# A change to a kernel

A Trainium2 kernel in raw Bass. Each change is traced through the code before it is run; then its result is given, and at the end why.

## The inputs

From the reference program:

~~~python
D_MODEL = 1024
BATCH = 1
SEQ = 128
DEPTH = 1
DEC_BATCH = 1
DEC_SEQ = 512
PAST_LEN = 128
GRID_W = 64
EPS = 1e-6
POOL_WIDTH = 256
POOL_GROUPS = 4
POOL_WINDOWS = (2, 4, 8, 16)
HYENA_WIDTH = 256
HYENA_BANDS = 16
HYENA_EMB = 1 + 2 * HYENA_BANDS
HYENA_FFN = 64
SCONV_WIDTH = 256
NA_HEADS = 8
NA_HEAD_DIM = 64
NA_WIDTH = NA_HEADS * NA_HEAD_DIM
NA_ROWS = 8
NA_COLS = 16
QBLK_COLS = 16
KBLK_COLS = 32
CTX_QBLK = 128
N_BRANCH = 4
IN_WIDTH = POOL_WIDTH + 3 * HYENA_WIDTH + 3 * SCONV_WIDTH + 3 * NA_WIDTH
MOE_GROUPS = 4
MOE_EXPERTS_PER_GROUP = 8
MOE_TOP_K = 2
MOE_D_FF = 256
kernel_name = 'hybrid_dit_step'
~~~

The reference program's inputs, by name, type and shape:

~~~text
x_prompt: float32 [1, 128, 1024]
x_sample: float32 [1, 512, 1024]
cache_k: float32 [1, 1, 128, 8, 64]
cache_v: float32 [1, 1, 128, 8, 64]
c: float32 [1, 1024]
c_ctx: float32 [1024]
w_ada: float32 [1, 1024, 6144]
b_ada: float32 [1, 6144]
norm_mix: float32 [1, 1024]
w_in: float32 [1, 1024, 3328]
w_gate: float32 [1, 1024, 4096]
b_gate: float32 [1, 4096]
pool_w: float32 [1, 4, 64, 64]
pool_scale: float32 [1, 256]
hyena_conv: float32 [1, 3, 768]
hyena_f1: float32 [1, 33, 64]
hyena_fb1: float32 [1, 64]
hyena_f2: float32 [1, 64, 64]
hyena_fb2: float32 [1, 64]
hyena_f3: float32 [1, 64, 256]
hyena_freq: float32 [1, 64]
hyena_decay: float32 [1, 256]
hyena_bias: float32 [1, 256]
sconv_w: float32 [1, 3, 256]
na_rpb: float32 [1, 8, 15, 31]
w_br_a: float32 [1, 256, 1024]
w_br_b: float32 [1, 256, 1024]
w_br_c: float32 [1, 256, 1024]
w_br_d: float32 [1, 512, 1024]
w_out: float32 [1, 1024, 1024]
norm_ffn: float32 [1, 1024]
w_route_group: float32 [1, 1024, 4]
b_route_group: float32 [1, 4]
w_route_exp: float32 [1, 4, 1024, 8]
b_route_exp: float32 [1, 4, 8]
w_e_gate: float32 [1, 4, 8, 1024, 256]
w_e_up: float32 [1, 4, 8, 1024, 256]
w_e_down: float32 [1, 4, 8, 256, 1024]
norm_final: float32 [1024]
~~~

## The kernel

This version passes the check below. Parts that the changes do not touch are left out, as marked.

~~~python
from contextlib import ExitStack
import numpy as np
import concourse.bass as bass
from concourse import mybir
F32 = mybir.dt.float32
U32 = mybir.dt.uint32
I32 = mybir.dt.int32
ALU = mybir.AluOpType
ACT = mybir.ActivationFunctionType
AX = mybir.AxisListType
P = 128
D = 1024
KD = D // P
TC, TL = 128, 512
T = TC + TL
NT = T // P
GRID_W = 64
HEADS, HD = 8, 64
NG, NE, FF = 4, 8, 256
EXPERTS = NG * NE
# ... lines 21 to 26 left out
WPAD = LPAD + TL + PAD
NBL, NBC = 3 * TL // 4, 3 * TC // 4
# ... lines 29 to 34 left out
TAB = 640
CHUNK = [[(64, 128, 1), (0, 64, 4)], [(0, 128, 1), (128, 128, 2)], [(0, 128, 2), (128, 128, 3)],
         [(0, 128, 3), (128, 64, 5)]]
CAP = 64
# ... lines 39 to 47 left out
_double, _single = list(range(WIDE)), list(range(WIDE, LONE))
# ... lines 49 to 53 left out
assert sorted(RANKS) == list(range(EXPERTS))
# ... lines 55 to 65 left out
CHUNKS = [256, 512, 768, 1024, 1280, 1536, 0, 1792, 2048, 2304, 2560, 2816, 3072]
V_CHUNKS = (11, 12)
CHUNK_OF = {at // P + i: c for c, at in enumerate(CHUNKS) if c < 11 for i in range(2)}
SLOT = {t: n % 8 for n, t in enumerate([2, 3, 4, 5, 6, 7, 8, 9, 10, 11, 12, 13, 0, 1])}
# ... lines 70 to 75 stand in the diff
    at, out = 0, {}
    for name, n in items:
        out[name] = (at, at + n)
        at += n
# ... lines 80 to 85 left out
CV = layout([("b_ada", 48), ("norm_mix", 8), ("b_gate", 32), ("norm_ffn", 8), ("pool_scale", 2),
# ... lines 87 to 90 left out
    def put(name, v):
        blob[:v.shape[0], CB[name][0]:CB[name][1]] = v
# ... lines 93 to 156 left out
HALVES = {3 * i + h: (4 + i, h) for i in range(8) for h in range(2)}
def make_steps():
    s = [("cond",), ("vec",), ("ada", 0)] + [("xT", t) for t in range(NT)]
    s += [("f1",), ("ada", 1), ("adaT", 0), ("ada", 2), ("adaT", 1), ("ada", 3), ("adaT", 2), ("adaT", 3)]
# ... lines 161 to 166 left out
    for b in range(len(BRANCHES)):
        for dj in range(KD):
            att = n < 4 * NT
            if att:
# ... lines 171 to 178 stand in the diff
            if n == 0:
                s += [("ckT",)]
            s += [("br", b, dj)]
            if att:
                s += [("O", n)]
            n += 1
            if (b, dj) == (3, 5):
                s += [("shift",)]
        if b == 2:
            s += [("rows",)]
    for t in range(NT):
        s += [("oa", t)]
# ... lines 191 to 196 left out
    s += [("route", NT - 1), ("early",), ("count",), ("pos", NT - 1), ("ids",), ("blocks",), ("perm",)]
    return s
STEPS = make_steps()
AT = {s: n for n, s in enumerate(STEPS)}
assert len(AT) == len(STEPS)
def loads_of(step):
    k = step[0]
    if k == "ada":
        return [("ada", step[1], h) for h in range(2)]
    if k in ("p", "pm", "pn"):
        return [("win", CHUNK_OF[step[1]])]
    if k == "v":
        return [("win", c) for c in V_CHUNKS]
    if k == "gate":
# ... lines 211 to 216 stand in the diff
        return [("branch", step[1], i) for i in range(BRANCHES[step[1]][2] // 2)]
    if k in ("oa", "ob"):
        return [("wout", i) for i in range(KD // 2)]
# ... lines 220 to 226 left out
LOADS = list(LAST.items())
PLACE, _used = {}, [[] for _ in range(RING + HELD)]
def is_held(name):
    return name[0] == "branch" or name[0:2] == ("ada", 3)
for _name, _last in LOADS:
# ... lines 232 to 234 left out
    _free = ("p", PAIRS[-1] + 1) if _name[0] == "branch" and _used[_slot][-1][0] == "ada" else None
# ... lines 236 to 240 left out
def build(nc, I, O):
    with ExitStack() as ctx:
        def sb(name, n, parts=P, dt=F32):
            return ctx.enter_context(nc.sbuf_tensor(name, [parts, n], dt))
        def sem(name):
            return ctx.enter_context(nc.semaphore(name))
        cb = sb("constants", CB["_"][1])
        colv = sb("colv", CV["_"][1])
        ada = sb("ada", 48 * 2)
# ... lines 250 to 259 left out
        RQ = sb("qkv_region", 12 * T)
        RP = sb("padded_region", 8 * WPAD)
        RD = sb("dft_region", 8 * NBL + 2 * NBC + 6 * TL + 2 * TC)
        RB = sb("bias_region", 1792)
        RH = sb("hyena_region", 8800)
        def c_(name, parts=P):
            return cb[0:parts, CB[name][0]:CB[name][1]]
        def v_(name):
            return colv[:, CV[name][0]:CV[name][1]]
# ... lines 269 to 278 left out
        x1 = RQ[:, 4 * T:12 * T].rearrange("p (t d) -> p t d", t=NT)
# ... lines 280 to 306 left out
        bias = [RB[:, TAB * h:TAB * (h + 1)] if h < 2 else RH[:, TAB * (h - 2):TAB * (h - 1)] for h in range(HEADS)]
# ... lines 308 to 317 left out
        gate = RP[:, 4 * T:6 * T].rearrange("p (i t) -> p i t", i=2)
# ... lines 319 to 328 left out
        rbias = RP[:, 288:324]
# ... lines 330 to 333 left out
        lg = RP[:, 324:504].rearrange("p (t n) -> p t n", t=NT)
        b0 = 504
        def take(n):
            nonlocal b0
            b0 += n
            return RP[:, b0 - n:b0]
# ... lines 340 to 360 left out
        early = RB[0:EXPERTS, 1640:1640 + 2 * CAP]
# ... lines 362 to 369 left out
        atplace = RP[:, 3 * D:3 * D + 2 * NT * 2 * CAP].rearrange("p (n j) -> p n j", j=2 * CAP)
        fin_n = RH[:, 2 * D:3 * D]
        held = RR[:, RING * SLOTF:(RING + HELD) * SLOTF]
        quarter = KD // 2 * HALF
        T4s = [RQ[:, 1152:1152 + quarter], RP[:, 2560:2560 + quarter]]
        Tx = [[(held[:, quarter * i:quarter * (i + 1)] if i < 3 else T4s[late]).rearrange("p (k t) -> p k t", k=KD // 2)
               for i in range(4)] for late in range(2)]
# ... lines 377 to 382 stand in the diff
            return [w[:, KD // 2 * k:KD // 2 * (k + 1), P * m:P * (m + 1)] for m in range(2) for k in range(2)]
        B11, B12, B21, B22 = [hT[:, KD // 2 * k:KD // 2 * (k + 1), HALF * h:HALF * (h + 1)] for k in range(2)
                              for h in range(2)]
        def tile_pieces(t, h):
            cells = TL - HALF
            if t < 14:
                row = pt[:, SLOT[t], :]
                if h:
                    return [(row[:, LPAD + TL - HALF:LPAD + TL], lambda x: x)]
                return [(row[:, CPAD:CPAD + TC], lambda x: x[:, 0:TC]),
                        (row[:, LPAD:LPAD + TL - HALF], lambda x: x[:, TC:HALF])]
# ... lines 394 to 396 left out
            r0, r1 = ((TL - HALF) // GRID_W, GR) if h else (0, (TL - HALF) // GRID_W)
            parts = [(0, (0, 4, QC))] if j < 4 else [(0, (0, 1, 8)), (448, (56, 1, 8)), (64, (8, 3, 16))]
            for at, (c, n, m) in parts:
                out.append((row[:, TC + at:TC + at + GR * n * m].rearrange("p (n r c) -> p r n c", n=n, r=GR)[:, r0:r1],
                            lambda x, c=c, n=n, m=m: x[:, (0 if h else TC):HALF].rearrange("p (r c) -> p r c", c=GRID_W)
# ... lines 402 to 410 left out
        psum_full = [sem(f"psum_full{i}") for i in range(4)]
        psum_free = [sem(f"psum_free{i}") for i in range(4)]
        ring_full = [sem(f"ring_full{i}") for i in range(RING + HELD)]
        blob_in, vecs_in, x_in, filt_in, dft_in, cache_in, bias01_in, pw_in, route_in, nfin_in = (
            sem(n) for n in ("blob_in", "vecs_in", "x_in", "filt_in", "dft_in", "cache_in", "bias01_in",
                             "pw_in", "route_in", "nfin_in"))
        shift_ready, shift_done = sem("router_shift_products"), sem("router_shift_done")
        rows_out, rows_in, list_init, list_out, places_done, perm_done = (
            sem(n) for n in ("rows_out", "rows_in", "list_init", "list_out", "places_done", "perm_done"))
        rpb_out, cond_in, ada_summed = sem("rpb_out"), sem("cond_in"), sem("modulation_summed")
        win_in, val_out, val_in = sem("window_in"), sem("values_out"), sem("values_in")
        h2_out = [sem(f"h2_out{i}") for i in range(2)]
        bias_in = [sem(f"bias_in{i}") for i in range(2)]
        x_again, kv_out, y_out = sem("x_again"), sem("kv_out"), sem("y_out")
        dve_own, act_own, pool_own = sem("dve_own"), sem("act_own"), sem("pool_own")
        (vec_done, scT_done, ssq_done, rms_done, xn_done, mod1_done, modulated, ident_in, rows_cleared, sin_in, sin_out, env_done, filt_done,
         abs_done, conv_done, u_done, hs_done, ysp_done, ya_pooled, yb_done, yc_done, padded_read, bias_ready01,
         bias_ready, exp_in, exp_out, merged_add, orow_done, mod_done, x1_done, ssq2_done, rms2_done,
         h2a_done, h2_done, gexp_in, gexp_out, mask_done, slots_done, flags_done, sel_done, list_ready) = (
            sem(n) for n in ("vec_done", "scT_done", "ssq_done", "rms_done", "xn_done", "mod1_done", "modulated", "ident_in", "rows_cleared", "sin_in",
# ... lines 431 to 435 left out
        def ps(step):
            return pair_ps[AT[step] % 4]
        def computed(eng, step):
            eng.wait_ge(psum_full[AT[step] % 4], AT[step] // 4 + 1)
        def drained(eng, step):
            eng.wait_ge(psum_free[AT[step] % 4], AT[step] // 4 + 1)
        def frees(ins, step):
            ins.then_inc(psum_free[AT[step] % 4], 1)
        def loaded(eng, name):
            slot, nth, _ = PLACE[name]
            eng.wait_ge(ring_full[slot], 16 * nth)
            return ring[slot]
        class Own:
            def __init__(self, eng, s):
                self.eng, self.s, self.n = eng, s, 0
            def put(self, ins):
                self.n += 1
                ins.then_inc(self.s, 1)
            def wait(self):
                self.eng.wait_ge(self.s, self.n)
            def link(self, ins):
                self.put(ins)
                self.wait()
        wsets = [(RA[:, 0:4096], RD[:, 0:D], RD[:, D:2 * D]), (RD[:, 2048:6144], RQ[:, 0:D], RQ[:, D:2 * D]),
# ... lines 460 to 470 left out
        xgT = [RP[:, 2 * D + HD2 * i:2 * D + HD2 * (i + 1)].rearrange("p (k h b) -> p k h b", k=4, h=2)
               for i in range(2)]
        yg = [RP[:, 3 * D + HD2 * i:3 * D + HD2 * (i + 1)] for i in range(BUFS)]
        w_full = [sem(f"expert_weights{i}") for i in range(SETS)]
        wd_full = [sem(f"expert_second_weights{i}") for i in range(SETS)]
        xg_full = [sem(f"gathered{i}") for i in range(BUFS)]
        y_sent = [sem(f"scattered{i}") for i in range(BUFS)]
        xT_full, xT_free, gu_full, gu_free, dn_full, dn_free, sil_done, ht_full, ht_free, ids_ready = (
            sem(n) for n in ("moe_x_turned", "moe_x_drained", "moe_up_full", "moe_up_free", "moe_down_full",
                             "moe_down_free", "moe_silu_done", "moe_hidden_turned", "moe_hidden_drained",
                             "expert_ids_ready"))
# ... lines 482 to 487 stand in the diff
        ov_w = sem("further_weights")
        MX, MG, MH, MD = ([pair_ps[n][:, HD2 * i:HD2 * (i + 1)] for i in range(2)] for n in range(4))
        fin_d = [RR[:, 2 * D * i:2 * D * (i + 1)].rearrange("p (s d) -> p s d", s=2) for i in range(NT)]
        fin_in = [sem(f"pair_rows_in{t}") for t in range(NT)]
        fin_first, fin_sum, fin_g2, fin_sq, fin_rms, fin_done = (
            sem(f"final_{n}") for n in ("first", "sum", "g2", "x2", "rms", "done"))
# ... lines 494 to 498 left out
        def _(sp):
            w_in, w_gate, w_out, w_ada = I["w_in"][0], I["w_gate"][0], I["w_out"][0], I["w_ada"][0]
            sp.dma_start(cb[:, 0:P], I["blob"][:, 0:P]).then_inc(ident_in, 16)
            sp.dma_start(cb[:, P:], I["blob"][:, P:]).then_inc(blob_in, 16)
            sp.dma_start(xrow[:, 0, :], I["x_prompt"][0]).then_inc(x_in, 16)
            sp.dma_start(xrow[:, 1:NT, :], I["x_sample"][0].rearrange("(t p) d -> p t d", p=P)).then_inc(x_in, 16)
            for name, _ in LOADS:
                at_slot, _, reader = PLACE[name]
                if reader:
                    computed(sp, reader)
                slot, landed = ring[at_slot], ring_full[at_slot]
                if name[0] in ("branch", "wout"):
                    src = w_out if name[0] == "wout" else [I["w_br_a"], I["w_br_c"], I["w_br_b"], I["w_br_d"]][name[1]][0]
                    at = 2 * P * name[-1]
                    sp.dma_start(slot.rearrange("p (k n) -> p k n", k=2),
                                 src[at:at + 2 * P, :].rearrange("(k p) n -> p k n", p=P)
                                 ).then_inc(landed, 16)
                else:
                    if name[0] == "ada":
                        src, at = w_ada, 512 * name[1] + CW_ * name[2]
                    elif name[0] == "win":
                        src, at = w_in, CHUNKS[name[1]]
                    else:
                        src, at = w_gate, D * BRANCHES[name[1]][1] + CW_ * name[2]
# ... lines 523 to 534 stand in the diff
            def load_one(dst, src, e, done):
                sp.dma_start(dst, src[e] if isinstance(e, int) else
                             src[bass.ds(e, 1)].rearrange("a p k n -> (a p) k n")).then_inc(done, 16)
            def load_up(e, s, done):
                load_one(wsets[s][0][:, 0], wg, e, done)
                load_one(wsets[s][0][:, 1], wu, e, done)
            def load_down(e, s, done):
                for f in range(2):
                    src = wd[e][:, f, :] if isinstance(e, int) else wd[bass.ds(e, 1)].rearrange("a p k n -> (a p) k n")[:, f, :]
                    sp.dma_start(wsets[s][2][f], src).then_inc(done, 16)
# ... lines 545 to 547 left out
            computed(sp, ("ob", NT - 1))
            for e in range(FIXED):
                load_expert(e, RANKS.index(e))
            computed(sp, ("route", NT - 1))
            sp.wait_ge(h2_done, NT)
            def expert_at(pos):
                return sp.value_load(expert_ids[0:1, pos:pos + 1].bitcast(I32), min_val=0, max_val=EXPERTS - 1)
            sp.wait_ge(ids_ready, 1)
# ... lines 556 to 559 left out
            for pos in range(SETS, EXPERTS):
                e = expert_at(pos)
                sp.wait_ge(gu_full, END[pos - SETS] + 1)
                load_up(e, pos % SETS, w_full[pos % SETS])
                if pos > SETS:
                    sp.wait_ge(dn_full, END[pos - 1 - SETS] + 1)
                    load_down(before, (pos - 1) % SETS, wd_full[(pos - 1) % SETS])
                before = e
            sp.wait_ge(dn_full, END[EXPERTS - 1 - SETS] + 1)
            load_down(before, (EXPERTS - 1) % SETS, wd_full[(EXPERTS - 1) % SETS])
            n = n_further(sp)
            sp.wait_ge(dn_full, NBLK)
            with sp.If(n > 0):
                with sp.Fori(0, n) as i:
                    sp.wait_ge(dn_full, NBLK + i)
                    e = sp.value_load(ovi[0:1, bass.ds(i, 1)].bitcast(I32), min_val=0, max_val=EXPERTS - 1)
                    load_up(e, 0, ov_w)
                    load_down(e, 0, ov_w)
            sp.wait_ge(scatters_done, 1)
            for t in range(NT):
                for s in range(2):
                    sp.dma_start(fin_d[t][:, s, :], out_d[s * T + t * P:s * T + (t + 1) * P, :]
                                 ).then_inc(fin_in[t], 16)
            for t in range(NT):
                sp.wait_ge(fin_done, t + 1)
                dst = O[0][0] if t == 0 else O[1][0][(t - 1) * P:t * P, :]
                sp.dma_start(dst, x1[:, t, :]).then_inc(y_out, 16)
            sp.wait_ge(y_out, 16 * NT)
            sp.wait_ge(kv_out, 32)
        @block.gpsimd
        def _(pool):
            own = Own(pool, pool_own)
# ... lines 592 to 617 left out
            pool.dma_start(RD[:, :], I["dft"]).then_inc(dft_in, 16)
# ... lines 619 to 661 left out
            pool.dma_start(O[3][0, 0].rearrange("t h d -> t (h d)"), vrow[:, 0, :]).then_inc(kv_out, 16)
            drained(pool, ("krow",))
            pool.dma_start(O[2][0, 0].rearrange("t h d -> t (h d)"), krow).then_inc(kv_out, 16)
# ... lines 665 to 694 left out
            for b in range(1, 4):
# ... lines 696 to 698 left out
                for dj in range(KD):
                    drained(pool, ("br", b, dj))
                    pool.tensor_tensor(merged[:, dj, :], merged[:, dj, :], gtmp, ALU.add).then_inc(merged_add, 1)
# ... lines 702 to 738 left out
            def step_over():
                pool.sem_inc(pool_steps, 1)
# ... lines 741 to 764 left out
            pool.sem_inc(scatters_done, 1)
# ... lines 766 to 770 left out
        def _(act):
            own = Own(act, act_own)
            act.dma_start(vrows[1][0:8, :], I["c_ctx"].rearrange("(r c) -> r c", c=P)).then_inc(cond_in, 16)
            act.dma_start(vrows[1][8:16, :], I["c"][0].rearrange("(r c) -> r c", c=P)).then_inc(cond_in, 16)
            def squares():
# ... lines 776 to 779 left out
                own.wait()
                act.activation(rms, ssq, ACT.Sqrt, bias=c_("eps"), scale=1.0 / D).then_inc(rms_done, 1)
            def p_tile(t):
                st = ("p", t)
                if t - t % 2 in PAIRS:
                    if t in PAIRS:
# ... lines 786 to 789 left out
                        act.activation(kept[late(t)][0], ps(st)[:, 0:HALF], ACT.Copy).then_inc(product_kept, 1)
# ... lines 791 to 795 left out
            for st in STEPS:
# ... lines 797 to 833 left out
                elif k == "dft":
# ... lines 835 to 840 left out
                    act.activation(hsp[0:m], ps(st)[0:m].rearrange("p (i c) -> p i c", i=2)[:, :, 256:512], ACT.Copy
                                   ).then_inc(hs_done, 1)
                elif k == "pw":
                    computed(act, st)
                    j = st[1]
                    frees(act.activation(yT[:, j, :], ps(st)[:, W0:1024], ACT.Copy,
                                         scale=v_("pool_scale")[:, j:j + 1]), st)
                elif k == "v":
                    computed(act, st)
                    frees(act.activation(vrow[:, st[1], :], ps(st)[:, 0:512], ACT.Copy), st)
                elif k == "krow":
                    computed(act, st)
                    act.wait_ge(padded_read, 1)
                    frees(act.activation(krow, ps(st)[:, 0:512], ACT.Copy), st)
                elif k == "ckT":
                    computed(act, st)
                    frees(act.activation(ckT.rearrange("p j t -> p (j t)"), ps(st)[:, 0:512], ACT.Copy), st)
                elif k == "S":
# ... lines 859 to 862 left out
                    act.activation(s_sb[:, m % 2, 0:w], s_sb[:, m % 2, 0:w], ACT.Exp,
                                   bias=negmax[:, m % 2:m % 2 + 1], accum_out=expsum[:, m % 2:m % 2 + 1]
                                   ).then_inc(exp_out, 1)
                elif k == "PT":
                    m = st[1]
                    computed(act, st)
                    if m >= 2:
                        computed(act, ("O", m // 2 - 1))
                    t = job(m)[1]
                    w = 3 if t else 1
                    frees(act.activation(pT[:, m % 2, 0:w, :].rearrange("p k q -> p (k q)"), ps(st)[:, 0:w * P],
                                         ACT.Copy), st)
                elif k == "OT":
                    computed(act, st)
                    n = st[1]
                    frees(act.activation(qT[:, n // NT, P * (n % NT):P * (n % NT + 1)], ps(st)[:, 0:P], ACT.Copy), st)
                elif k == "gate":
                    b, dj = st[1:]
                    n = b * KD + dj
                    computed(act, st)
                    if n == 0:
                        act.wait_ge(padded_read, 1)
                    if n >= 2:
                        drained(act, ("br", (n - 2) // KD, (n - 2) % KD))
# ... lines 887 to 892 stand in the diff
                        act.wait_ge(rows_out, 16)
                    act.wait_ge(x1_done, 2 * t + 1)
                    own.link(act.activation(junk[:, 0:HD2], x1[:, t, 0:HD2], ACT.Square, accum_out=ssq_first[:, t:t + 1]))
                    own.put(act.activation(ssq_part[:, t:t + 1], ssq_first[:, t:t + 1], ACT.Identity, bias=c_("eps"),
                                           scale=1.0 / D))
                elif k == "ob":
                    t = st[1]
                    act.wait_ge(x1_done, 2 * t + 2)
                    own.link(act.activation(junk[:, HD2:D], x1[:, t, HD2:D], ACT.Square, accum_out=ssq[:, t:t + 1]))
                    act.activation(rms[:, t:t + 1], ssq[:, t:t + 1], ACT.Sqrt, bias=ssq_part[:, t:t + 1], scale=1.0 / D
                                   ).then_inc(ssq2_done, 1)
                elif k in ("ha", "hb"):
                    t, k0 = st[1], 4 * int(k == "hb")
                    computed(act, st)
                    frees(act.activation(hT[:, k0:k0 + 4, P * t:P * (t + 1)],
                                         ps(st)[:, 0:HD2].rearrange("p (k t) -> p k t", k=4), ACT.Copy), st)
# ... lines 909 to 912 left out
            def turned(n, u):
# ... lines 914 to 916 left out
                act.activation(xgT[u].rearrange("p k h b -> p (k h b)"), MX[u], ACT.Copy).then_inc(xT_free, 1)
# ... lines 918 to 932 left out
            for n in range(NT + 2):
                if n < NT:
                    a = fin_d[n][:, 0, :]
                    act.wait_ge(fin_in[n], 32)
                    act.activation(a, a, ACT.Copy, scale=wA[:, n:n + 1]).then_inc(fin_first, 1)
# ... lines 938 to 944 left out
        def _(dve):
            own = Own(dve, dve_own)
            link, put = own.link, own.put
            ts, tt, stt = dve.tensor_scalar, dve.tensor_tensor, dve.scalar_tensor_tensor
            dve.memset(RD[:, 0:1024], 0.0).then_inc(rows_cleared, 1)
# ... lines 950 to 1003 left out
            def pool_mixer(j):
# ... lines 1005 to 1022 left out
                own.wait()
# ... lines 1024 to 1026 left out
            def sum_weights(t):
                n = PAIRS.index(t)
                w = loaded(dve, ("win", CHUNK_OF[t])).rearrange("p (k n) -> p k n", k=KD)
                A11, A12, A21, A22 = quarters(w)
                S1, S2, S4 = Sx[late(t)]
# ... lines 1032 to 1036 left out
                tt(S4, A12, S2, ALU.subtract).then_inc(weight_sums, 1)
            def spread(t, h, a, b):
# ... lines 1039 to 1042 left out
                own.wait()
                return tt(to, columns(a), columns(b), ALU.add)
            def combine(st):
                k, t = st
                left, right = ps(st)[:, 0:HALF], ps(st)[:, 512:512 + HALF]
                s, y = kept[late(t)]
                computed(dve, st)
                if k == "p" and t in PAIRS:
                    if t == 14:
                        dve.wait_ge(bias_ready01, 2)
                    dve.wait_ge(product_kept, PAIRS.index(t) + 1)
# ... lines 1054 to 1067 left out
            def router_products():
# ... lines 1069 to 1074 left out
                own.wait()
# ... lines 1076 to 1081 left out
            def route(t):
                st = ("route", t)
                one = slice(t, t + 1)
# ... lines 1085 to 1109 left out
            def lists(t):
# ... lines 1111 to 1121 left out
                own.wait()
                dve.sem_inc(places_done, 1)
# ... lines 1124 to 1142 left out
            def hyena_out(c):
# ... lines 1144 to 1149 left out
                for s in range(2):
                    put(stt(outs[s], both(uc[:, c, :])[s], v_("hyena_bias")[:, c:c + 1], outs[s], ALU.mult, ALU.add))
                own.wait()
                put(tt(outs[0], outs[0], both(x0[:, c, :])[0], ALU.mult))
                tt(outs[1], outs[1], both(x0[:, c, :])[1], ALU.mult).then_inc(yb_done, 1)
            def softmax(m):
# ... lines 1156 to 1168 left out
                else:
                    put(ts(s[:, 0:TC], ps(st)[:, 0:TC], SCALE, None, ALU.mult))
                    at, w = BIAS0[t - 1], TC + KEYS[t - 1]
                    frees(stt(s[:, TC:w], ps(st)[:, TC:w], SCALE, bias[h][:, at:at + w - TC], ALU.mult, ALU.add), st)
# ... lines 1173 to 1176 left out
            def attention_out(n):
                st = ("O", n)
                computed(dve, st)
                dve.wait_ge(exp_out, 2 * n + 2)
                if n:
                    drained(dve, ("O", n - 1))
                link(dve.reciprocal(rsum, expsum))
                if n >= 1:
                    computed(dve, ("OT", n - 1))
                put(ts(orow[:, 0:HD], ps(st)[:, 0:HD], rsum[:, 0:1], None, ALU.mult))
                frees(ts(orow[:, HD:P], ps(st)[:, HD:P], rsum[:, 1:2], None, ALU.mult), st)
            def merge(b, dj):
# ... lines 1189 to 1195 stand in the diff
                    frees(tt(merged[:, dj, :], ps(st)[:, W0:1024], gate[:, n % 2, :], ALU.mult), st)
                    return
# ... lines 1198 to 1203 stand in the diff
                computed(dve, PLACE["ada", c, h][2])
                if c > 4:
                    computed(dve, ("part", c - 1, h))
                sums = [apart[:, h, :], w[:, 0, :]]
                for kt in range(KD):
                    for kind in range(2):
                        if kt == 0:
                            own.wait()
                            put(ts(sums[kind], w[:, 0, :], sc[:, kind, 0:1], None, ALU.mult))
                        else:
                            dve.wait_ge(dve_own, own.n - 1)
                            put(stt(sums[kind], w[:, kt, :], sc[:, kind, kt:kt + 1], sums[kind], ALU.mult, ALU.add))
                own.wait()
                dve.sem_inc(ada_summed, 1)
            def ada_half(st):
# ... lines 1219 to 1221 left out
                frees(tt(ada[:, 2 * at:2 * at + 4].rearrange("p (m k) -> p m k", k=2),
                         ps(st)[:, 0:4].rearrange("p (m k) -> p m k", k=2),
                         v_("b_ada")[:, at:at + 2].unsqueeze(2).to_broadcast([P, 2, 2]), ALU.add), st)
            def ada_columns(st):
                c = st[1]
                computed(dve, st)
                b = v_("b_ada")[:, 4 * c:4 * c + 4].unsqueeze(2).to_broadcast([P, 4, 2])
                if c == 0:
                    drained(dve, ("vec",))
                frees(tt(ada[:, 8 * c:8 * c + 8].rearrange("p (m k) -> p m k", k=2),
                         ps(st)[:, 0:8].rearrange("p (m k) -> p m k", k=2), b, ALU.add), st)
            def col(part, k):
                return ada[:, 16 * part:16 * part + 16].rearrange("p (m k) -> p k m", k=2)[:, k, :]
            for st in STEPS:
# ... lines 1236 to 1253 left out
                elif k == "adaT":
                    ada_columns(st)
                    if st[1] == 3:
# ... lines 1257 to 1268 left out
                        T1, T2, T3, T4 = Tx[0]
                        link(tt(T1, B12, B11, ALU.subtract))
                        link(tt(T2, B22, T1, ALU.subtract))
                        tt(T3, B22, B12, ALU.subtract).then_inc(input_sums, 1)
                        tt(T4, B21, T2, ALU.subtract).then_inc(input_sums, 1)
                elif k == "part":
# ... lines 1275 to 1288 left out
                elif k == "pn":
                    combine(st)
                    n = PAIRS.index(st[1])
# ... lines 1292 to 1307 left out
                elif k == "v" and st[1] == 0:
                    dve.wait_ge(padded_read, 1)
                    computed(dve, ("p", 1))
                    T1, T2, T3, T4 = Tx[1]
                    tt(T4, B21, T2, ALU.subtract).then_inc(input_sums, 1)
                    sum_weights(14)
                elif k == "S":
# ... lines 1315 to 1326 stand in the diff
                    mv = mod[:, :].rearrange("p (i m) -> p i m", m=KD)
                    drained(dve, ("part", 11, 0))
                    drained(dve, ("part", 11, 1))
                    for kind in range(2):
                        put(dve.tensor_copy(mv[:, kind, :], col(5, kind)))
                        put(dve.tensor_copy(mv[:, 2 + kind, :], col(2, kind)))
                        put(stt(mv[:, 4 + kind, :], col(4, kind), 1.0, v_("norm_ffn"), ALU.add, ALU.mult))
                        put(dve.tensor_copy(mv[:, 6 + kind, :], col(3, kind)))
                    own.wait()
                    dve.sem_inc(mod_done, 1)
                    computed(dve, st)
                    frees(dve.tensor_copy(junk[0:64, 0:P], ps(st)[0:64, 0:P]), st)
                elif k == "shift":
# ... lines 1340 to 1344 left out
                    own.wait()
                    frees(ins, st)
                elif k in ("oa", "ob"):
                    t, h = st[1], int(k == "ob")
                    kind, half = min(t, 1), slice(HD2 * h, HD2 * (h + 1))
# ... lines 1350 to 1357 stand in the diff
                    frees(tt(tmp, ps(st)[:, 0:HD2], rowb[:, 2 + kind, half], ALU.mult), st)
                    drained(dve, st)
                    tt(x1[:, t, half], x1[:, t, half], tmp, ALU.add).then_inc(x1_done, 1)
                    dve.wait_ge(x1_done, 2 * t + h + 1)
# ... lines 1362 to 1371 left out
                elif k == "early":
                    computed(dve, st)
                    frees(dve.tensor_copy(early, ps(st)[0:EXPERTS, 0:2 * CAP]), st)
                    drained(dve, st)
                elif k == "count":
# ... lines 1377 to 1381 left out
                    own.wait()
# ... lines 1383 to 1385 left out
                elif k == "ids":
# ... lines 1387 to 1389 left out
                    dve.sem_inc(ids_ready, 1)
                elif k == "blocks":
                    computed(dve, st)
                    for b in range(2):
                        at = slice(CAP * b, CAP * (b + 1))
                        put(tt(idxT[:, P * b:P * (b + 1)].rearrange("e (h j) -> e h j", h=2),
                               *(x.unsqueeze(1).to_broadcast([EXPERTS, 2, CAP]) for x in
                                 (ps(st)[0:EXPERTS, at], early[:, at])), ALU.add))
                    for b in range(2):
                        ins = tt(idxT[:, P * (2 + b):P * (3 + b)].rearrange("e (h b j) -> e h b j", h=2, b=2)[:, :, b, :],
                                 *(x.unsqueeze(1).to_broadcast([EXPERTS, 2, HALFCAP]) for x in
                                   (ps(st)[0:EXPERTS, 0:HALFCAP], early[:, 0:HALFCAP])), ALU.add)
                        if b == 0:
                            put(ins)
                    own.wait()
                    frees(ins, st)
                elif k == "perm":
# ... lines 1407 to 1414 left out
                    own.wait()
# ... lines 1416 to 1418 left out
            tt(r5[3], r5[2], r5[1], ALU.subtract).then_inc(gexp_in, 1)
# ... lines 1420 to 1489 left out
            for n in range(NT + 2):
# ... lines 1491 to 1494 left out
                if 0 <= n - 1 < NT:
                    t = n - 1
                    dve.wait_ge(fin_g2, t + 1)
                    tt(x1[:, t, :], x1[:, t, :], fin_d[t][:, 0, :], ALU.add).then_inc(fin_sq, 1)
                if n >= 2:
# ... lines 1500 to 1502 left out
                    stt(x1[:, t, :], x1[:, t, :], rstd[:, t:t + 1], fin_n, ALU.mult, ALU.mult).then_inc(fin_done, 1)
        @block.tensor
        def _(pe):
# ... lines 1506 to 1511 left out
            def product(out, weights, columns):
                for kt in range(KD // 2):
                    ins = mm(out, weights[:, kt, :], columns[:, kt, :], start=(kt == 0), stop=(kt == KD // 2 - 1))
                return ins
            def p_pair(k, t, w):
                left, right = p_[:, 0:HALF], p_[:, 512:512 + HALF]
                A11, A12, S3, A22 = quarters(w)
                S1, S2, S4 = Sx[late(t)]
                T1, T2, T3, T4 = Tx[late(t)]
# ... lines 1521 to 1523 left out
                if k == "pm":
                    pe.wait_ge(weight_sums, PAIRS.index(t) + 1)
# ... lines 1526 to 1550 left out
            for n, st in enumerate(STEPS):
# ... lines 1552 to 1596 left out
                elif k == "adaT":
                    drained(pe, ("ada", st[1]))
# ... lines 1599 to 1649 left out
                elif k == "v":
                    t = st[1]
                    for h, name in enumerate(loads_of(st)):
                        w = loaded(pe, name).rearrange("p (k n) -> p k n", k=KD)
# ... lines 1654 to 1675 left out
                elif k == "O":
# ... lines 1677 to 1685 left out
                                 stop=(t == 0))
                        for i, (_, rows, tile) in enumerate(CHUNK[t - 1] if t else []):
                            ins = mm(out, pT[0:rows, m % 2, i + 1, :], vtile[tile][:, of_head], start=False, stop=(i == 1))
# ... lines 1689 to 1694 stand in the diff
                    at = P * (dj % 2)
                    for kt in range(KD):
                        ins = wide(p_, w[:, kt, at:at + P], hT[:, kt, :], kt == 0, kt == KD - 1)
                elif k == "br":
                    b, dj = st[1:]
                    kb = BRANCHES[b][2]
                    if dj == 0:
# ... lines 1702 to 1707 left out
                        else:
                            drained(pe, ("OT", 4 * NT - 1))
                    for i in range(kb):
                        if i % 2 == 0:
                            w = loaded(pe, ("branch", b, i // 2)).rearrange("p (k n) -> p k n", k=2)
                        src = (yaT, ycT, ybT, qT)[b][:, min(i, 1) if b < 3 else i, :]
                        at = slice(P * dj, P * (dj + 1))
# ... lines 1715 to 1724 left out
                elif k == "shift":
                    pe.wait_ge(shift_ready, 1)
                    ins = mm(p_[:, 0:72], c_("ones"), shift_sums, start=True, stop=True)
                elif k in ("oa", "ob"):
# ... lines 1729 to 1732 left out
                elif k in ("ha", "hb"):
                    t, half = st[1], int(k == "hb")
                    if half and t < NT - 1:
                        drained(pe, STEPS[AT[("oa", t + 1)] - 4])
                        out_half(t + 1, 0, 0, BEGUN)
                    pe.wait_ge(x1_done, 2 * t + half + 1)
                    for i in range(4):
                        kt = 4 * half + i
                        ins = turn(p_[:, P * i:P * (i + 1)], x1[:, t, P * kt:P * (kt + 1)])
                elif k == "route":
                    t = st[1]
                    drained(pe, ("shift",))
# ... lines 1745 to 1772 left out
                elif k == "blocks":
                    pe.wait_ge(places_done, NT)
                    drained(pe, ("early",))
# ... lines 1776 to 1923 left out
~~~

## The check

Each version is built for the chip and then run in the instruction-level simulator with its race detector on. The run must end, and the outputs must be finite and agree with the reference within bounds. A version can fail by a data race, a semaphore race, a deadlock, NaN or inf, wrong values, a read of memory that it has not written, or a refusal by the build. The simulator fills memory that was never written with NaN and refuses most reads of bytes that still belong to an earlier tile.

## Change 1, to the kernel above

~~~diff
--- before.py
+++ after.py
@@ -70,6 +70,7 @@
 BRANCHES = [(0, 0, 2), (2, 2, 2), (1, 1, 2), (3, 3, 4)]
 PAIRS = [4, 6, 8, 10, 12, 0, 14, 16, 18, 20]
 HALF = T // 2
+GPAIRS = list(range(4 * NT, len(BRANCHES) * KD, 2))
 def pair(t):
     return [("p", t), ("pm", t), ("pn", t), ("p", t + 1)]
 def layout(items):
@@ -171,8 +172,14 @@
                 s += [("S", 2 * n), ("S", 2 * n + 1)]
             if 0 < n <= 4 * NT:
                 s += [("OT", n - 1)]
-            s += [("gate", b, dj)]
-            if n - 1 in HALVES:
+            if n in GPAIRS:
+                s += [("gp", n), ("gm", n)]
+                s += [("part",) + HALVES[n - 1]] if n - 1 in HALVES else []
+                s += [("gn", n), ("gq", n)]
+                s += [("part",) + HALVES[n]] if n in HALVES else []
+            elif n < GPAIRS[0]:
+                s += [("gate", b, dj)]
+            if n - 1 in HALVES and n < GPAIRS[0]:
                 s += [("part",) + HALVES[n - 1]]
             if att:
                 s += [("PT", 2 * n), ("PT", 2 * n + 1)]
@@ -211,6 +218,10 @@
         n = step[1] * KD + step[2]
         early = [("ada",) + HALVES[n]] if n in HALVES else []
         return early + [("gate", step[1], step[2] // 2)]
+    if k in ("gp", "gm", "gn", "gq"):
+        n = step[1]
+        early = [("ada",) + HALVES[i] for i in (n, n + 1) if i in HALVES] if k == "gp" else []
+        return early + [("gate", n // KD, n % KD // 2)]
     if k == "part":
         return [("ada", step[1], step[2])]
     if k == "br":
@@ -377,6 +388,10 @@
         Sx = [[x[:, 512 * i:512 * (i + 1)].rearrange("p (k m) -> p k m", k=KD // 2) for i in range(3)]
               for x in (RQ[:, 2432:2432 + 1536], RP[:, 0:1536])]
         kept = [[x[:, HALF * i:HALF * (i + 1)] for i in range(2)] for x in (RQ[:, 3968:3968 + 640], RP[:, 3840:3840 + 640])]
+        Tg = [x1[:, 0:5, :].rearrange("p t d -> p (t d)")[:, quarter * i:quarter * (i + 1)]
+              .rearrange("p (k t) -> p k t", k=KD // 2) for i in range(4)]
+        Sg = [x.rearrange("p (k m) -> p k m", k=KD // 2) for x in (RD[:, 5120:5632], RD[:, 5632:6144], RP[:, 1760:2272])]
+        kept_g = [RP[:, 4480 + HALF * i:4480 + HALF * (i + 1)] for i in range(2)]
         def late(t):
             return int(t >= 14)
         def quarters(w):
@@ -482,6 +497,8 @@
         scatters_done, pool_steps = sem("scatters_done"), sem("pool_steps")
         input_sums, weight_sums, product_kept = (
             sem(n) for n in ("input_sums", "weight_sums", "product_kept"))
+        g_input_sums, g_weight_sums, g_kept, gate_mixed, gate_ready = (
+            sem(n) for n in ("gate_input_sums", "gate_weight_sums", "gate_product_kept", "gates_mixed", "gates_ready"))
         flags_counted, further_turned = sem("further_counted"), sem("further_listed")
         FC_PS, FL_PS = pair_ps[2][:, 2 * P:3 * P], pair_ps[2][:, HD2 + 2 * P:HD2 + 3 * P]
         ov_idx_in, ov_idx_ready = sem("further_idx_in"), sem("further_idx_ready")
@@ -523,12 +540,9 @@
                     sp.dma_start(slot.rearrange("p (k n) -> p k n", k=KD),
                                  src[:, at:at + CW_].rearrange("(k p) n -> p k n", p=P)
                                  ).then_inc(landed, 16)
-                if name == ("branch", 3, 1):
-                    computed(sp, ("O", 4 * NT - 1))
-                    sp.wait_ge(kv_out, 32)
-                    sp.dma_start(x1[:, 0, :], I["x_prompt"][0]).then_inc(x_again, 16)
-                    sp.dma_start(x1[:, 1:NT, :], I["x_sample"][0].rearrange("(t p) d -> p t d", p=P)
-                                 ).then_inc(x_again, 16)
+            computed(sp, ("gq", GPAIRS[-1]))
+            sp.dma_start(x1[:, 0, :], I["x_prompt"][0]).then_inc(x_again, 16)
+            sp.dma_start(x1[:, 1:NT, :], I["x_sample"][0].rearrange("(t p) d -> p t d", p=P)).then_inc(x_again, 16)
             wg = I["w_e_gate"].rearrange("l g e (h p k) f -> (l g e) p h (k f)", h=2, p=P)
             wu = I["w_e_up"].rearrange("l g e (h p k) f -> (l g e) p h (k f)", h=2, p=P)
             wd = I["w_e_down"].rearrange("l g e (k p) n -> (l g e) p k n", p=P)
@@ -887,6 +901,21 @@
                     g = BRANCHES[b][1]
                     frees(act.activation(gate[:, n % 2, :], ps(st)[:, W0:1024], ACT.Sigmoid,
                                          bias=v_("b_gate")[:, KD * g + dj:KD * g + dj + 1]), st)
+                elif k == "gp":
+                    n = st[1]
+                    if n == GPAIRS[0]:
+                        computed(act, ("OT", 4 * NT - 1))
+                    else:
+                        drained(act, ("gq", n - 2))
+                    computed(act, st)
+                    act.activation(kept_g[0], ps(st)[:, 0:HALF], ACT.Copy).then_inc(g_kept, 1)
+                elif k in ("gn", "gq"):
+                    n = st[1] + int(k == "gq")
+                    act.wait_ge(gate_mixed, n - GPAIRS[0] + 1)
+                    b, dj = n // KD, n % KD
+                    g = BRANCHES[b][1]
+                    act.activation(gate[:, n % 2, :], gate[:, n % 2, :], ACT.Sigmoid,
+                                   bias=v_("b_gate")[:, KD * g + dj:KD * g + dj + 1]).then_inc(gate_ready, 1)
                 elif k == "oa":
                     t = st[1]
                     if t == 0:
@@ -1189,7 +1218,10 @@
                 st = ("br", b, dj)
                 n = b * KD + dj
                 computed(dve, st)
-                drained(dve, ("gate", b, dj))
+                if n < GPAIRS[0]:
+                    drained(dve, ("gate", b, dj))
+                else:
+                    dve.wait_ge(gate_ready, n - GPAIRS[0] + 1)
                 if b == 0:
                     if n == 0:
                         computed(dve, ("idft", 1))
@@ -1198,6 +1230,53 @@
                 if n > KD:
                     dve.wait_ge(merged_add, n - KD)
                 frees(tt(gtmp, ps(st)[:, W0:1024], gate[:, n % 2, :], ALU.mult), st)
+            def sum_gate_weights(n):
+                w = loaded(dve, ("gate", n // KD, n % KD // 2)).rearrange("p (k n) -> p k n", k=KD)
+                A11, A12, A21, A22 = quarters(w)
+                S1, S2, S4 = Sg
+                if n > GPAIRS[0]:
+                    computed(dve, ("gn", n - 2))
+                link(tt(S1, A21, A22, ALU.add))
+                put(tt(A21, A11, A21, ALU.subtract))
+                link(tt(S2, S1, A11, ALU.subtract))
+                tt(S4, A12, S2, ALU.subtract).then_inc(g_weight_sums, 1)
+            def sum_gate_input():
+                T1, T2, T3, T4 = Tg
+                computed(dve, ("O", 4 * NT - 1))
+                dve.wait_ge(kv_out, 32)
+                link(tt(T1, B12, B11, ALU.subtract))
+                tt(T2, B22, T1, ALU.subtract).then_inc(g_input_sums, 1)
+                sum_gate_weights(GPAIRS[0])
+                tt(T3, B22, B12, ALU.subtract).then_inc(g_input_sums, 1)
+                dve.wait_ge(g_input_sums, 2)
+                tt(T4, B21, T2, ALU.subtract).then_inc(g_input_sums, 1)
+            def mix_gates(st):
+                k, n = st
+                left, right = ps(st)[:, 0:HALF], ps(st)[:, 512:512 + HALF]
+                s, y = kept_g
+                one, two = (gate[:, i, :] for i in range(2))
+                computed(dve, st)
+                if k == "gp":
+                    dve.wait_ge(g_kept, GPAIRS.index(n) + 1)
+                    frees(tt(one[:, 0:HALF], right, s, ALU.add), st)
+                elif k == "gm":
+                    drained(dve, ("gp", n))
+                    link(tt(s, right, s, ALU.add))
+                    frees(tt(y, left, s, ALU.add), st)
+                elif k == "gn":
+                    drained(dve, ("gm", n))
+                    tt(one[:, HALF:T], right, y, ALU.add).then_inc(gate_mixed, 1)
+                    put(tt(two[:, HALF:T], left, y, ALU.add))
+                    dve.wait_ge(gate_mixed, n - GPAIRS[0] + 1)
+                    own.wait()
+                    frees(tt(s, left, s, ALU.add), st)
+                else:
+                    drained(dve, ("gn", n))
+                    put(tt(two[:, 0:HALF], left, s, ALU.add))
+                    own.wait()
+                    dve.sem_inc(gate_mixed, 1)
+                    dve.sem_inc(psum_free[AT[st] % 4], 1)
+                drained(dve, st)
             def sum_half(c, h):
                 sc = scT[:, :].rearrange("p (c k) -> p c k", c=2)
                 w = loaded(dve, ("ada", c, h)).rearrange("p (k n) -> p k n", k=KD)
@@ -1315,12 +1394,24 @@
                     softmax(st[1])
                 elif k == "O":
                     attention_out(st[1])
+                    if st[1] == 4 * NT - 1:
+                        sum_gate_input()
+                elif k in ("gp", "gm", "gn", "gq"):
+                    mix_gates(st)
+                    n = st[1]
+                    if k == "gp" and n in HALVES:
+                        sum_half(*HALVES[n])
+                    elif k == "gn" and n < GPAIRS[-1]:
+                        sum_gate_weights(n + 2)
                 elif k == "gate":
                     n = st[1] * KD + st[2]
                     if n in HALVES:
                         sum_half(*HALVES[n])
                 elif k == "br":
                     merge(st[1], st[2])
+                    n = st[1] * KD + st[2]
+                    if n in GPAIRS and n + 1 in HALVES:
+                        sum_half(*HALVES[n + 1])
                     if st[1:] == (3, 3):
                         router_products()
                 elif k == "rows":
@@ -1350,8 +1441,10 @@
                     computed(dve, st)
                     if t == 0 and h == 0:
                         dve.wait_ge(rows_in, 128)
+                        dve.wait_ge(x_again, 16)
+                        computed(dve, ("shift",))
+                    if (k, t) == ("oa", 1):
                         dve.wait_ge(x_again, 32)
-                        computed(dve, ("shift",))
                     tmp = h2row[:, t % 2, half]
                     if t >= 2 and h == 0:
                         dve.wait_ge(h2_out[t % 2], 32 * (t // 2))
@@ -1689,6 +1782,28 @@
                 elif k == "OT":
                     drained(pe, ("O", st[1]))
                     ins = turn(p_[:, 0:P], orow)
+                elif k in ("gp", "gm", "gn", "gq"):
+                    n_ = st[1]
+                    left, right = p_[:, 0:HALF], p_[:, 512:512 + HALF]
+                    w = loaded(pe, ("gate", n_ // KD, n_ % KD // 2)).rearrange("p (k n) -> p k n", k=KD)
+                    A11, A12, S3, A22 = quarters(w)
+                    S1, S2, S4 = Sg
+                    T1, T2, T3, T4 = Tg
+                    if k == "gp":
+                        product(left, A11, B11)
+                        ins = product(right, A12, B21)
+                    elif k == "gm":
+                        pe.wait_ge(g_weight_sums, GPAIRS.index(n_) + 1)
+                        pe.wait_ge(g_input_sums, 1)
+                        product(left, S1, T1)
+                        ins = product(right, S2, T2)
+                    elif k == "gn":
+                        pe.wait_ge(g_input_sums, 2)
+                        product(left, S3, T3)
+                        ins = product(right, S4, B22)
+                    else:
+                        pe.wait_ge(g_input_sums, 3)
+                        ins = product(left, A22, T4)
                 elif k == "gate":
                     b, dj = st[1:]
                     w = loaded(pe, loads_of(st)[-1]).rearrange("p (k n) -> p k n", k=KD)
~~~

### Trace

1. Hunks in order.
 - `GPAIRS`: 20, 22, 24, 26, 28, 30 (NT = 5, 32 gates).
 - `make_steps`: gates 20 to 31 become `gp, gm, gn, gq` per pair, and `part` steps move.
 - `loads_of`: loads for those steps.
 - Buffers: `Tg` on `x1`, `Sg` in RD and RP, `kept_g` in RP.
 - Five new semaphores.
 - SP: the `x_again` loads move behind the whole `LOADS` loop; the waits on `O` and `kv_out` go and one on `gq` 30 comes.
 - ACT: keeps the first product, then applies Sigmoid in place to `gate`.
 - DVE: `merge` waits on `gate_ready`; sums and `mix_gates` are added; `sum_half` calls move.
 - DVE `oa`: the wait on `x_again` is split into 16 and 32.
 - PE: seven products per pair.

2. Steps and halves. `HALVES` has keys 18, 19, 21, 22 near the end, giving (10,0), (10,1), (11,0), (11,1). Step n = 19 emits `part` (10,0). Pair 20 emits gp, gm, `part` (10,1), gn, gq. Pair 22 emits gp, gm, `part` (11,0), gn, gq, `part` (11,1). DVE runs `sum_half(11,0)` after `br` 20 and `sum_half(11,1)` at gp 22, each before its `part`. The wait `computed(dve, ("part", c - 1, h))` names steps already behind. Every half keeps one sum and one product.

3. Is the arithmetic right? `quarters` gives A11, A12, A21, A22 by (m, k), and B is by (k, h). gp gives P1 = A11·B11 and P2 = A12·B21, so `one[:, 0:HALF]` is C11. gm gives S1·T1 and S2·T2, so s = P1 + S2T2 and y = s + S1T1. gn gives S3·T3 and S4·B22, so `one[:, HALF:T]` = y + S4B22 is C12 and `two[:, HALF:T]` = y + S3T3 is C22. gq has T4 = B21 − T2, which makes the last term positive: C21 = s + S3T3 + A22T4. That is the Winograd form, and S3 is the overwritten A21 quarter of the ring slot, written before `g_weight_sums` rises because `link` on S2 waits for it.

4. Shapes and PSUM. A quarter is 4·320 = 1280 columns; four make 5120, exactly five tiles of `x1`. Each product is 128 by 320 floats inside one 512-float bank; left and right start at 0 and 512. The three `Sg` pieces hold 512 columns each. RD has 8·384 + 2·96 + 3072 + 256 = 6592 columns, so 6144 is in bounds. The other occupants of the `Sg` and `kept_g` ranges at that time are in omitted lines.

5. Can `Tg` overwrite attention data? `x1` is `RQ[:, 4 * T:12 * T]`, the K and V region. DVE waits `computed(dve, ("O", 4 * NT - 1))` and `dve.wait_ge(kv_out, 32)` before T1. The two removed SP waits are therefore inherited: DVE sums, then PE gq 30, then SP. The attention output `qT` occupies the first 2560 columns, below `Tg`.

6. Counts on `gate_mixed` and `gate_ready`. Pair 20: gn raises `gate_mixed` to 1 and gq to 2. Pair 26: 7 and 8. Pair 30: 11 and 12. ACT waits for n − 20 + 1, which gives the same numbers; `merge` of `br` 20 waits for 1, of `br` 31 for 12. Both halves of `one` are complete at the first increment because DVE has drained gp. `two` is covered by `own.wait()` before `sem_inc`.

7. Reuse of `gate`, `kept_g` and `Sg`. DVE rewrites `gate[0]` at gp 22 after `merge` of `br` 20 waited for its Sigmoid; `br` 21 waits `merged_add` 13, which Pool raises only after draining `br` 20. ACT rewrites `kept_g[0]` after `drained(act, ("gq", n - 2))`. In `sum_gate_weights(22)`, `computed(dve, ("gn", n - 2))` puts PE's last use of S1, S2 and S4 behind. ACT's read of the gp left bank precedes DVE's `frees`, through `g_kept`.

8. Could the earlier load requests lock the ring? At `O` 19 DVE needs gate chunk (2,2). Live slots then are ada (10,1), ada (11,0) and that chunk: three. At gn 20 DVE needs (2,3); even if its slot must wait for gq 20, PE can compute gq 20 without DVE's later work, since `g_input_sums` has reached 3. `RING` and the placement rule are omitted.

9. The moved `x_again` loads. After `computed(sp, ("gq", GPAIRS[-1]))`, SP issues two DMAs without a wait between them: `x1[:, 0, :]` and `x1[:, 1:NT, :]`, each `.then_inc(x_again, 16)`. Readiness of the destination is fine, by step 5. The Trainium skill's DMA page says a DMA's 16 increments come from engines finishing independently, and that two DMAs in flight on one semaphore can fill each other's count.

10. Who waits? DVE at `oa`, t = 0, h = 0: `dve.wait_ge(x_again, 16)`, then `computed(dve, ("shift",))`, then it reads and adds into `x1[:, 0, :]`. Could another line place the full first transfer before this? `rows_in` 128 is a different transfer, and `shift` is a PE product; neither waits on `x_again`. The 32 wait stands only at `("oa", 1)`, after tile 0's first half was added.

11. Numbers for a bad schedule. The destinations cover 128 partitions, so each DMA may use all 16 engines. Suppose the first has posted 15 and one engine has finished its share of the second: the semaphore reads 16 while a share of `x1[:, 0, :]` is missing. The same queue does not help: that page says completion is not FIFO per issuing engine and that a later DMA on it is not ordered behind an earlier one. So increments of either DMA can satisfy the 16, whereas the former wait for 32 needed both in full.

12. Is the second wait sound? At `oa` 1, 32 is the full total of both transfers, so tiles 1 to 4 are safe. Only the intermediate 16 is ambiguous. Stale bytes of tile 0 would be `Tg` values, hence finite: a data race in `x1` is the consequence, behind the ambiguous wait itself.

13. Weighing. The Winograd sums, gate counters and buffer reuse close on printed lines; the occupants of RD and RP stay unseen. The fault found is the wait for 16 on a semaphore that two unordered in-flight DMAs raise to 32. It stands in the code on every schedule, so the race detector is expected to report it as a semaphore race first.

Verdict before the run: it fails with a semaphore race (chance of passing: 14 in 100).

### Result

The version failed with a semaphore race.

~~~text
SemaphoreRace: DVE (I-4437) waits for semaphore $142 x_again >= 16, which can be met by SP (I-175) (incremented it to 16) and also by SP (I-176) (incremented it to 32): on hardware the wait may pass after either.
~~~

## Trying a fix

Steps 9 to 11 found it: `$142 x_again` >= 16 at DVE I-4437 is the `oa` 0 wait; SP I-175 and I-176 are the two `x1` loads. A wait between them orders the second load after the counted 16, without another semaphore.

~~~diff
--- before.py
+++ after.py
@@ -543,4 +543,5 @@
             computed(sp, ("gq", GPAIRS[-1]))
             sp.dma_start(x1[:, 0, :], I["x_prompt"][0]).then_inc(x_again, 16)
+            sp.wait_ge(x_again, 16)
             sp.dma_start(x1[:, 1:NT, :], I["x_sample"][0].rearrange("(t p) d -> p t d", p=P)).then_inc(x_again, 16)
             wg = I["w_e_gate"].rearrange("l g e (h p k) f -> (l g e) p h (k f)", h=2, p=P)
~~~

Before the second load is issued, only the first can raise `x_again`, so SP passes at 16 with tile 0 landed. The increment to 32 is then ordered after the increments that DVE counts, and the split waits stay. The new wait needs only a DMA already issued, so it adds no cycle. The remaining risk is a second fault in the unseen occupants of the RD and RP ranges. Chance of passing: 82 in 100.

The patched version passed the check.

The run confirms that ordering the second load behind the first removes the ambiguity; the patched version was not run on a chip. The fault is cured with more order than needed: a semaphore for the second load would also do. Given up is the overlap of the two `x1` loads, and SP issues what follows only after the first has landed. The split between `oa` 0 and `oa` 1 stays.

## Why change 1 failed

A wait for part of a semaphore's total is sound only if no other increment can stand in for one that it counts. The Trainium skill's DMA page gives the reason: a DMA's 16 increments come from engines that finish independently. Before the change, `dve.wait_ge(x_again, 32)` took the total of both loads. On a chip DVE could add into leftover `Tg` data; that harm was not run in this kernel.

The trace in hindsight. The forecast of a semaphore race was right, and steps 9 to 11 decided it. Step 5's place for `qT` and its "K and V region" rest on left-out lines, as does step 8's ring depth, and step 4 left the occupants of RD and RP open. The patched version keeps those lines and passed, so in the simulator these doubts closed without a finding; a chip is not run. The stale tile 0 of steps 11 and 12 is a consequence of the same wait, and the patched version does not have it.

To carry over. When one wait for the total of several DMAs on a shared semaphore is split into earlier partial waits, check that no other DMA in flight can supply part of the smaller count; give each its own semaphore, issue the later one only after the earlier one's full count or after the partial wait itself, or keep waiting for the full total.
